# A change to a kernel

A Trainium2 kernel in Tile. Each change is traced through the code before it is run; then its result is given, and at the end why.

## The inputs

From the reference program:

~~~python
D_MODEL = 1024
BATCH = 1
SEQ = 256
DEPTH = 2
GRID_W = 64
CTX_LEN = 256
N_MIXERS = 3
N_MOD = 9
D_FF = 2816
MACARON_W = 0.5
NORM_EPS = 1e-6
NEG_INF = -1e9
DA_HEADS = 8
DA_HEAD_DIM = 64
DA_Q_BLOCK = 128
ROPE_BASE = 10000.0
ROPE_PAIRS = DA_HEAD_DIM // 4
NA_HEADS = 16
NA_HEAD_DIM = D_MODEL // NA_HEADS
NA_ROWS = 8
NA_COLS = 16
RW_HEAD = 64
RW_HEADS = D_MODEL // RW_HEAD
RW_DECAY_LORA = 64
RW_AAA_LORA = 64
RW_GATE_LORA = 160
RW_LN_EPS = 64e-5
RMS_EPS = 1e-6
Q_BLOCK = 128
MLA_HEADS = 4
MLA_NOPE = 64
MLA_ROPE = 32
MLA_V = 64
MLA_Q_LORA = 256
MLA_KV_LORA = 128
MLA_WIDTH = MLA_HEADS * MLA_V
ROPE_THETA = 10000.0
GDN_HEADS = 4
GDN_DK = 128
GDN_DV = 128
GDN_CONV = 4
GDN_CHUNK = 64
GDN_WIDTH = GDN_HEADS * GDN_DV
MOBA_HEADS = 4
MOBA_DH = 64
MOBA_BLOCK = 256
MOBA_TOPK = 3
MOBA_WIDTH = MOBA_HEADS * MOBA_DH
T5_BUCKETS = 32
T5_MAX_DIST = 2048
MIX_WIDTH = MLA_WIDTH + GDN_WIDTH + MOBA_WIDTH
IN_COLS = sum(IN_SIZES)
_drawn_inputs = setup_inputs
def setup_inputs(seed=0):
    out = dict(first_inputs(seed))
    for name, value in second_inputs(seed + 1).items():
        if name != "x":
            out[name + "_2"] = value
    return out
def setup_inputs(seed=0):
    import zlib
    import numpy as np
    out = dict(_drawn_inputs(seed))
    spreads = {}
    factors = {'da_subln_g': 3.15,
     'na_rpb': 5.884,
     'norm_w_2': 6.126,
     'mla_q_norm_2': 8.0,
     'mla_kv_norm_2': 8.0,
     'gdn_norm_w_2': 8.0,
     't5_table_2': 3.663,
     'final_norm_w_2': 2.808}
    for name, (base, spread) in spreads.items():
        noise = np.random.default_rng([zlib.crc32(name.encode()), seed]).standard_normal(out[name].shape)
        drawn = base * np.exp(spread * noise) if base else spread * noise
        out[name] = __import__('jax').numpy.asarray(drawn.astype(out[name].dtype))
    for name, factor in factors.items():
        out[name] = (out[name] * factor).astype(out[name].dtype)
    return out
~~~

## The kernel

This version passes the check below. Parts that the changes do not touch are left out, as marked.

~~~python
import math
from contextlib import ExitStack, contextmanager
import numpy as np
import concourse.bass as bass
import concourse.tile as tile
from concourse import mybir
import concourse._compat as _compat
def _quiet(msg, *args, **kwargs):
    pass
_compat.warn_once_per_call_stack = _quiet
_compat.log.warn_once_per_call_stack = _quiet
try:
    import concourse.bass as _b
    _b.log.warn_once_per_call_stack = _quiet
except Exception:
    pass
F = mybir.dt.float32
R = mybir.dt.float32r
AF = mybir.ActivationFunctionType
OP = mybir.AluOpType
AX = mybir.AxisListType
D = 1024
DT = 8
FT = 22
FA = 12
EPS = 1e-6
BIG = -1e30
LAM0 = 0.8 - 0.6 * math.exp(-0.3 * 0)
N_W = 8
KEEP = 2
AHEAD = 4
N_RAW = 4
SWAP = [(i + 16) % 32 for i in range(32)]
class Split:
    def __init__(self, hi, lo):
        self.hi, self.lo = hi, lo
    def at(self, f):
        return f(self.hi), f(self.lo)
class Net:
    def __init__(self, es, tc, I, O, stages=None, dump=None):
        self.tc, self.nc, self.I, self.O = tc, tc.nc, I, O
        self.stages, self.dump = stages, dump
        self.anchor = self.last_load = None
        self.cst = self.pool(es, "cst", 1)
        self.wp = self.pool(es, "wp", N_W)
        self.rawp = self.pool(es, "rawp", N_RAW)
        self.up = self.pool(es, "up", 8)
        self.yp = self.pool(es, "yp", 4)
        self.tmp = self.pool(es, "tmp", 3)
        self.col = self.pool(es, "col", 4)
        self.nps = self.pool(es, "nps", 1, space=bass.MemoryType.PSUM)
    def pool(self, es, name, bufs, **k):
        return es.enter_context(self.tc.tile_pool(name=name, bufs=bufs, reuse_waits="tile", **k))
    @contextmanager
    def psum(self, **tags):
        with ExitStack() as es:
            self.banks = self.pool(es, "ps" + "_".join(tags), 1, space=bass.MemoryType.PSUM)
            self.nbank = tags
            yield
    @contextmanager
    def space(self, name, n):
        with ExitStack() as es:
            self.bp = self.pool(es, name, n)
            yield
    def big(self, shape=(128, 1024), dt=F, tag="b"):
        return self.bp.tile(list(shape), dt, name=tag, tag=tag)
    def t2(self, shape=(128, 512), dt=F, tag="s", bufs=None):
        return self.tmp.tile(list(shape), dt, name=tag, tag=tag, bufs=bufs)
    def c4(self, shape=(128, 4, 256)):
        return self.tmp.tile(list(shape), F, name="c4", tag="c4", bufs=3)
    def r1(self, w=256):
        return self.tmp.tile([128, w], F, name=f"r{w}", tag=f"r{w}", bufs=4 if w == 256 else 2)
    def bank(self, tag, shape=(128, 512)):
        return self.banks.tile(list(shape), F, name=tag, tag=tag, bufs=self.nbank[tag])
    def small(self, w, tag):
        return self.col.tile([128, w], F, name=tag, tag=tag)
    def const(self, shape, name, tag=None):
        return self.cst.tile(list(shape), F, name=name, tag=tag or name)
    def weight(self, src, w=1024):
        nc = self.nc
        raw = self.raw(src, w)
        s = Split(*[self.wp.tile([128, 1024], R, name="w", tag="w") for _ in range(2)])
        self.split(raw[:, :w], s.hi[:, :w], s.lo[:, :w])
        return s
    def raw_tile(self, tag="raw", bufs=None):
        return (self.rawp if tag == "raw" else self.cbp).tile([128, 1024], F, name=tag, tag=tag, bufs=bufs)
    def raw(self, src, w=1024, tag="raw", bufs=None):
        raw = self.raw_tile(tag, bufs)
        self.last_load = self.nc.sync.dma_start(raw[:, :w], src).ins.name
        return raw
    def split(self, x, hi, lo):
        self.nc.scalar.activation(hi, x, AF.Copy)
        self.anchor = self.nc.vector.tensor_tensor(lo, x, hi.bitcast(F), op=OP.subtract).ins.name
    def mm(self, out, lhsT, rhs, start, stop, bank=None):
        mm = self.nc.tensor.matmul
        if bank is None:
            return mm(out, lhsT, rhs, start=start, stop=stop)
        n = bank.get("groups", 0)
        if n:
            bank["done"] = bank.get("done", 0) + bool(stop)
            ins = mm(out, lhsT, rhs, start=start and "first" not in bank, stop=stop and bank["done"] == n)
            if start:
                if "first" in bank:
                    self.after(ins, bank["first"])
                else:
                    bank["first"] = ins.ins.name
            if stop:
                for name in bank.setdefault("ends", []):
                    self.after(ins, name)
                bank["ends"].append(ins.ins.name)
        else:
            ins = mm(out, lhsT, rhs, start=start, stop=stop)
            if start and "last" in bank:
                self.after(ins, bank["last"])
            bank["last"] = ins.ins.name
        return ins
    def after(self, ins, name):
        self.tc.add_manual_dep(ins.ins, name, mybir.DependencyInfo(
            mybir.DependencyClass.NoSync, mybir.DependencyReason.DATA), reason="order")
    def mm3(self, outs, stat, movs, start, stop, banks=None):
        sh, sl = stat
        banks = banks or [None] * len(outs)
        for o, (mh, ml), b in zip(outs, movs, banks):
            self.mm(o, sh, mh, start, False, b)
            self.mm(o, sh, ml, False, False, b)
        for o, (mh, ml), b in zip(outs, movs, banks):
            self.mm(o, sl, mh, False, stop, b)
    def transpose(self, out, x):
        self.nc.tensor.transpose(out, x, self.ident)
    def setup(self):
        nc, I = self.nc, self.I
        self.ones = self.const([128, 128], "ones")
# ... lines 133 to 143 left out
    def load_x(self):
        self.nc.sync.dma_start(self.h[:, :, 0:256], self.I["xT"])
    def load_rest(self):
        nc, I = self.nc, self.I
        ins = nc.sync.dma_start(self.h[:, :, 256:512], I["cT"])
        if self.last_load:
            self.after(ins, self.last_load)
        nc.sync.dma_start(self.n2, I["n2"])
        nc.sync.dma_start(self.ng[1], I["ng"][1])
        nc.sync.dma_start(self.adab[1], I["adab"][1])
    def ada_first(self):
        nc, I = self.nc, self.I
        self.last_load = None
        p = [self.bank("ac") for _ in range(2)]
        shift = self.ada_chunks(0, [0])
# ... lines 159 to 181 left out
    def ada_chunks(self, l, mods):
# ... lines 183 to 185 left out
        def one(m, t):
            n = (m if l else max(m - 1, 0)) * DT + t
            nh = 2 if (l == 0 or m < 5) else 1
            def f():
                w = self.raw(src[n], tag="ra", bufs=2)
                for j in range(nh):
                    junk = w if j == nh - 1 else self.c4().rearrange("p a b -> p (a b)")
                    ins = nc.vector.scalar_tensor_tensor(junk, w, 1.0, self.cb[:, j], op0=OP.mult, op1=OP.mult,
                                                         accum_out=self.mod[l][:, m, t, j:j + 1])
                    if self.anchor:
                        self.after(ins, self.anchor)
            return f
        def bias(m):
            nh = 2 if (l == 0 or m < 5) else 1
            def f():
                nc.vector.tensor_tensor(
                    self.mod[l][:, m, :, :nh], self.mod[l][:, m, :, :nh],
                    self.adab[l][:, m].unsqueeze(2).broadcast_to([128, DT, nh]), op=OP.add)
            return f
# ... lines 205 to 207 left out
    def spread(self, thunks, steps):
        thunks = list(thunks)
        done = 0
        for i in range(steps):
            want = -(-(i + 1) * len(thunks) // steps)
            while done < min(want, len(thunks)):
                thunks[done]()
                done += 1
            yield
        while True:
            yield
    def pre_cols(self, l, which, j):
        a = self.const([128, DT], f"pa{l}{which}{j}", tag=f"pa{which}{j}")
        self.nc.vector.scalar_tensor_tensor(a, self.mod[l][:, 3 * which + 1, :, j], 1.0, self.ng[l][:, 2 * which],
                                            op0=OP.add, op1=OP.mult)
        return a, self.mod[l][:, 3 * which, :, j]
    def post_cols(self, l, which, factor, j):
        a = self.const([128, DT], f"po{l}{which}{j}", tag=f"po{which}{j}")
        self.nc.vector.scalar_tensor_tensor(a, self.mod[l][:, 3 * which + 2, :, j], factor,
                                            self.ng[l][:, 2 * which + 1], op0=OP.mult, op1=OP.mult)
        return a
    def rstd(self, ss, n):
        nc = self.nc
        ss = ss if isinstance(ss, list) else [ss]
        w = ss[0].shape[-1]
        p = self.nps.tile([128, 512], F, name="n", tag="n")[:, :w]
        for i, x in enumerate(ss):
            self.mm(p, self.ones, x, i == 0, i == len(ss) - 1)
        r, v = self.r1(w), ss[-1]
        nc.scalar.activation(r, p, AF.Abs_reciprocal_sqrt, bias=self.eps, scale=1.0 / n)
        nc.vector.scalar_tensor_tensor(v, p, EPS * n, r, op0=OP.add, op1=OP.mult)
        nc.vector.scalar_tensor_tensor(v, v, -0.5 / n, r, op0=OP.mult, op1=OP.mult)
        nc.vector.scalar_tensor_tensor(r, v, 1.5, r, op0=OP.add, op1=OP.mult)
        return r
    def square(self, x, w=256):
        s = self.r1(w)
        self.nc.scalar.activation(s, x, AF.Square)
        return s
    def sumsq4(self, x):
        nc = self.nc
        s = self.c4()
        nc.scalar.activation(s, x, AF.Square)
        nc.vector.tensor_tensor(s[:, 0:2], s[:, 0:2], s[:, 2:4], op=OP.add)
        nc.vector.tensor_tensor(s[:, 0], s[:, 0], s[:, 1], op=OP.add)
        return s[:, 0]
    def hs(self, j, b):
        return self.h[:, 4 * b:4 * b + 4, 256 * j:256 * j + 256]
    def add_normed(self, y, cols, j):
        nc = self.nc
        ss = []
        for b in range(2):
            self.table(y[b][:, 0, 0:1])
            ss.append(self.sumsq4(y[b]))
            for t in range(4):
                k = 4 * b + t
                nc.scalar.activation(y[b][:, t], y[b][:, t], AF.Copy, scale=cols[:, k:k + 1])
        r = self.rstd(ss, D).unsqueeze(1).broadcast_to([128, 4, 256])
        last = None
        for b in range(2):
            ins = nc.vector.tensor_tensor(y[b], y[b], r, op=OP.mult)
            if last:
                self.after(ins, last)
            hh = self.hs(j, b)
            last = nc.vector.tensor_tensor(hh, hh, y[b], op=OP.add).ins.name
    def table(self, x):
        self.nc.scalar.activation(self.col.tile([128, 1], F, name="tb", tag="tb", bufs=1), x, AF.Abs_reciprocal_sqrt)
    def new_u(self, n=2):
        g = 4 // n
        t = lambda: self.up.tile([128, g, 256 * n], R, name="u", tag="u")
        return g, [Split(t(), t()) for _ in range(DT // g)]
    @staticmethod
    def us(u, k, c0, c1):
        g, ts = u
        s = ts[k // g]
        return s.hi[:, k % g, c0:c1], s.lo[:, k % g, c0:c1]
    def norm_r(self, j):
        r = self.rstd([self.sumsq4(self.hs(j, b)) for b in range(2)], D)
        return r.unsqueeze(1).broadcast_to([128, 4, 256])
    def normed(self, u, cols, shift, j, r=None, dve=False):
        nc = self.nc
        r = self.norm_r(j) if r is None else r
        g, ts = u
        c = slice(256 * j, 256 * j + 256)
        for b in range(2):
            x = self.c4()
            nc.vector.tensor_tensor(x, self.hs(j, b), r, op=OP.mult)
            for t in range(4):
                k = 4 * b + t
                if dve:
                    nc.vector.tensor_scalar(x[:, t], x[:, t], cols[:, k:k + 1], shift[:, k:k + 1], op0=OP.mult,
                                            op1=OP.add)
                else:
                    nc.scalar.activation(x[:, t], x[:, t], AF.Identity, scale=cols[:, k:k + 1],
                                         bias=0.0 if shift is None else shift[:, k:k + 1])
                if t % g == g - 1:
                    s = ts[k // g]
                    self.split(x[:, t + 1 - g:t + 1], s.hi[:, :, c], s.lo[:, :, c])
    def scaled(self, cols):
        nc = self.nc
        u = self.new_u(1)
        ss = []
        for b in range(2):
            ss.append(self.sumsq4(self.hs(0, b)))
            for t in range(4):
                k = 4 * b + t
                hi, lo = self.us(u, k, 0, 256)
                h = self.hs(0, b)[:, t]
                nc.scalar.activation(hi, h, AF.Copy, scale=cols[:, k:k + 1])
                nc.vector.scalar_tensor_tensor(lo, h, cols[:, k:k + 1], hi.bitcast(F), op0=OP.mult, op1=OP.subtract)
        r = self.rstd(ss, D)
        p, bank = self.nps.tile([128, 512], F, name="n", tag="n"), {}
        for t in range(2):
            self.mm(p[:, t:t + 1], r[0:1, t * 128:t * 128 + 128], self.ones[0:1, 0:1], True, True, bank)
        rk = self.bp.tile([128, 256], F, name="rk", tag="rk", bufs=1)
        rc = self.const([128, 2], "rc")
        nc.vector.tensor_copy(rk, r)
        nc.vector.tensor_copy(rc, p[:, 0:2])
        return u, rk, rc
    def ffn(self, n, u, halves, mid, xdone, extra=()):
        nc, I = self.nc, self.I
        extra = self.spread(extra, 2 * (FT - AHEAD) + 12)
        g = {}
        width = 256 * halves
        def gat(f, c0, c1):
            s = g[f // 2]
            return s.hi[:, f % 2, c0:c1], s.lo[:, f % 2, c0:c1]
        def part(f, ws, c0, c1):
            w = c1 - c0
            if w == 512:
                (pa, pb), ab = [self.bank("ab") for _ in range(2)], None
            else:
                p = self.bank("ab", (128, 2, 256))
                pa, pb, ab = p[:, 0], p[:, 1], {}
            for p, wt in zip((pa, pb), ws):
                for k in range(DT):
                    self.mm3([p], wt.at(lambda x: x[:, k * 128:(k + 1) * 128]), [self.us(u, k, c0, c1)],
                             k == 0, k == DT - 1, [ab])
            if f // 2 not in g:
                g[f // 2] = Split(*[self.big((128, 2, 512), R) for _ in range(2)])
            s = self.t2()[:, :w]
            nc.scalar.activation(s, pa, AF.Silu)
            nc.vector.tensor_tensor(s, s, pb, op=OP.mult)
            self.split(s, *gat(f, c0, c1))
        fin = lambda f: [self.weight(I["fin"][n, 2 * f + i]) for i in range(2)]
        fout = lambda dh, fp: self.weight(I["fout"][n, dh, fp])
        y = [[self.yp.tile([128, 4, 256], F, name="y", tag="y") for _ in range(2)] for _ in range(halves)]
        def into(w, fp, outs, banks, js, first, last):
            for f2 in range(2):
                f = 2 * fp + f2
                for m in range(4):
                    self.mm3([outs(m, j) for j in js], w.at(lambda x: x[:, f2 * 512 + m * 128:f2 * 512 + (m + 1) * 128]),
                             [gat(f, *j) for j in js], f == first, f == last, [banks(m, j) for j in js])
        with self.space("ffn", 12):
            f0 = 0
            if halves == 2:
                ws = fin(0)
                mid()
                for f in range(AHEAD):
                    ws = fin(f) if f else ws
                    part(f, ws, 0, 256)
                f0 = AHEAD
                for f in [f0 - 1] + list(range(f0 - 1)):
                    part(f, ws if f == f0 - 1 else fin(f), 256, 512)
            def wide(f):
                ws = []
                for i in range(2):
                    ws.append(self.weight(I["fin"][n, 2 * f + i]))
                    next(extra)
                part(f, ws, 0, width)
            for f in range(f0, FA):
                wide(f)
            for dh in range(2):
# ... lines 380 to 384 left out
                for m in range(4):
                    for j in range(halves):
                        nc.scalar.activation(y[j][dh][:, m], ps[m][:, 256 * j:256 * j + 256], AF.Copy)
            for f in range(FA, FT):
                wide(f)
            fps = range(FA // 2, FT // 2)
            keep = {}
            def second(j, dh, order):
                ps = [(self.bank("ac", (128, 2, 256)), {"groups": 2}) for _ in range(2)]
                order = list(order)
                for fp in order:
                    w = keep.pop((dh, fp), None) or fout(dh, fp)
                    into(w, fp, lambda m, j: ps[m // 2][0][:, m % 2], lambda m, j: ps[m // 2][1],
                         [(256 * j, 256 * j + 256)], 2 * order[0], 2 * order[-1] + 1)
                    if j == 0 and dh == 1 and halves == 2 and fp >= FT // 2 - KEEP:
                        keep[dh, fp] = w
                for b in range(2):
                    yy = y[j][dh][:, 2 * b:2 * b + 2]
                    nc.vector.tensor_tensor(yy, yy, ps[b][0], op=OP.add)
            second(0, 0, fps)
            second(0, 1, fps)
            xdone(y[0])
            if halves == 2:
                second(1, 1, list(fps)[-KEEP:] + list(fps)[:-KEEP])
                second(1, 0, fps)
                return y[1]
    def proj(self, src, u, c0, c1, tag="ab", m=128, w=None):
        w = w or self.weight(src, 8 * m)
        p = self.bank(tag)[:m, :c1 - c0]
        for k in range(DT):
            self.mm3([p], w.at(lambda x: x[:, k * m:(k + 1) * m]), [self.us(u, k, c0, c1)], k == 0, k == DT - 1)
        return p
    def v_tiles(self, src, u, mid):
# ... lines 418 to 420 left out
        def go(tts, vh):
            ps = {tt: self.bank("ac") for tt in tts}
            first = tts[0] == 0 or vh == 0
            order = list(range(4)) if first else list(range(4 - KEEP, 4)) + list(range(4 - KEEP))
            for kc in order:
                w = keep.pop((vh, kc), None) or self.weight(src[vh, kc])
                if tts[0] == 0 and vh == 1 and kc >= 4 - KEEP:
                    keep[vh, kc] = w
                for k2 in range(2):
                    k = 2 * kc + k2
                    for tt in tts:
                        self.mm3([ps[tt]], self.us(u, k, tt * 128, tt * 128 + 128),
                                 [w.at(lambda x: x[:, k2 * 512:(k2 + 1) * 512])], k == 2 * order[0],
                                 k == 2 * order[-1] + 1)
            for tt in tts:
                if v[tt] is None:
                    v[tt] = self.yp.tile([128, 1024], F, name="v", tag="y")
                nc.scalar.activation(v[tt][:, vh * 512:(vh + 1) * 512], ps[tt], AF.Copy)
        mid()
        go((0, 1), 0)
        go((0, 1), 1)
# ... lines 442 to 444 left out
    def out_proj(self, src, o, halves, xdone):
        nc = self.nc
        y = [[None, None] for _ in range(halves)]
        keep = {}
        def steps(c, j):
            tag = "ab" if (c, j) == (0, 0) else "ac"
            pp = [(self.bank(tag, (128, 2, 256)), {"groups": 2}) for _ in range(2)]
            order = list(range(4 - KEEP, 4)) + list(range(4 - KEEP)) if (c, j) == (1, 1) else list(range(4))
            for hp in order:
                w = keep.pop((c, hp), None) or self.weight(src[c, hp])
                if halves == 2 and j == 0 and c == 1 and hp >= 4 - KEEP:
                    keep[c, hp] = w
                if hp == order[0]:
                    yield
                for h2 in range(2):
                    h = 2 * hp + h2
                    for m in range(4):
                        self.mm3([pp[m // 2][0][:, m % 2]], w.at(lambda x: x[:, h2 * 512 + m * 128:h2 * 512 + (m + 1) * 128]),
                                 [o(h, j)], h == 2 * order[0], h == 2 * order[-1] + 1, [pp[m // 2][1]])
                yield
            y[j][c] = self.yp.tile([128, 4, 256], F, name="y", tag="y")
            for b in range(2):
                nc.scalar.activation(y[j][c][:, 2 * b:2 * b + 2], pp[b][0], AF.Copy)
        def go(*a):
            for _ in steps(*a):
                pass
        first = steps(0, 0)
        def rest():
            for _ in first:
                pass
            go(1, 0)
            xdone(y[0])
            if halves == 2:
                go(1, 1)
                go(0, 1)
                return y[1]
        return first, rest
    def stack(self, q, k, tile_):
        nc = self.nc
        nq, nk = q.shape[-1], k.shape[-1]
        a, b = [self.wp.tile([128, 2, n], R, name="w", tag="w") for n in (nq, nk)]
        kl = tile_((128, nk), "kl")
        for j in range(2):
            own, other = slice(64 * j, 64 * j + 64), slice(64 - 64 * j, 128 - 64 * j)
            nc.scalar.activation(a[own, j], q[own], AF.Copy)
            nc.scalar.activation(b[own, j], k[own], AF.Copy)
            nc.vector.tensor_tensor(a[other, j], q[own], a[own, j].bitcast(F), op=OP.subtract)
            nc.vector.tensor_tensor(kl[own], k[own], b[own, j].bitcast(F), op=OP.subtract)
            nc.scalar.activation(b[other, j], k[own], AF.Copy)
        return a, b, kl
    def score(self, s, ops, j, q0, q1, k0, k1):
        a, b, kl = ops
        own = slice(64 * j, 64 * j + 64)
        self.mm(s, a[:, j, q0:q1], b[:, j, k0:k1], True, False)
        self.mm(s, a[own, j, q0:q1], kl[own, k0:k1], False, True)
    def diff_consts(self):
        nc, I = self.nc, self.I
# ... lines 502 to 515 left out
    def diff_attention(self, u, mid, xdone):
        nc, I = self.nc, self.I
        with self.space("da", 1):
# ... lines 519 to 525 left out
            def project(h):
# ... lines 527 to 530 left out
                qk = self.bp.tile([128, 2, 512], F, name="qk", tag="qk", bufs=1)
# ... lines 532 to 539 left out
                return self.stack(qk[:, 0], qk[:, 1],
                                  lambda shape, tag: self.bp.tile(list(shape), R, name=tag, tag=tag, bufs=1))
# ... lines 542 to 560 left out
            def values(h, es):
                po, pob = self.bank("ab"), {}
                for half in range(2):
                    k0, nkt = (0, 4) if half == 0 else (256, 2)
                    pT = self.bp.tile([128, nkt, 256], F, name=f"pT{half}", tag=f"pT{half}", bufs=1)
# ... lines 566 to 579 left out
                o = self.bp.tile([128, 2, 512], R, name="o", tag="o", bufs=8)
# ... lines 581 to 597 left out
    def nb_attention(self, u, mid, xdone):
        nc, I = self.nc, self.I
        with self.space("na", 1):
            tile_ = lambda shape, tag, bufs, dt=F: self.bp.tile(list(shape), dt, name=tag, tag=tag, bufs=bufs)
# ... lines 602 to 605 left out
            def project(hp):
                wq, wk = ws.pop()
                pq = self.proj(None, u, 0, 256, w=wq)
                pk = self.proj(None, u, 0, 512, w=wk)
                ws.append(weights(hp + 1))
                qk = tile_((128, 768), "qk", 1)
                nc.scalar.activation(qk[:, 0:256], pq, AF.Copy, scale=0.125)
                nc.scalar.activation(qk[:, 256:768], pk, AF.Copy)
                return self.stack(qk[:, 0:256], qk[:, 256:768], lambda shape, tag: tile_(shape, tag, 1, R))
# ... lines 615 to 673 left out
            rest()
    def softmax_small(self, rows, scale, bias, n, e):
        nc = self.nc
        mx, sm = self.small(1, "smx"), self.small(1, "ssm")
        nc.vector.tensor_tensor_reduce(e[:, :n], rows, bias, 1.0, -3e38, op0=OP.add, op1=OP.max, accum_out=mx)
        nc.vector.tensor_scalar(mx, mx, -scale, None, op0=OP.mult)
        nc.scalar.activation(e[:, :n], e[:, :n], AF.Exp, bias=mx, scale=scale, accum_out=sm)
        nc.vector.reciprocal(sm, sm)
        nc.vector.tensor_scalar(e[:, :n], e[:, :n], sm, None, op0=OP.mult)
    def causal_pair(self, q, k, v, scale, bias, gate, x):
        nc = self.nc
        pTs = []
        for j in range(2):
# ... lines 687 to 697 left out
            pT = self.bp.tile([128, 384], F, name="pT", tag="pT", bufs=2)
# ... lines 699 to 706 left out
    def second_consts(self):
        nc, I = self.nc, self.I
        c = self.bp.tile([128, 1176], F, name="c2", tag="c2", bufs=1)
# ... lines 710 to 717 left out
        self.lvl = self.bp.tile([128, 3, 128], F, name="lvl", tag="lvl", bufs=1)
        nc.sync.dma_start(self.lvl, I["lvl"])
        self.sel = self.bp.tile([128, 15, 128], F, name="sel", tag="sel", bufs=1)
# ... lines 721 to 723 left out
    def small_params(self, l):
        nc, I = self.nc, self.I
        cw = self.const([128, 12, 4], f"cw{l}")
        nc.sync.dma_start(cw, I["conv"][l])
        prm = self.const([128, 4], f"prm{l}")
        nc.sync.dma_start(prm, I["prm"][l])
        abt = self.const([128, 2, 4], f"abt{l}")
        for j, nm in enumerate(("alog", "dtb")):
            nc.sync.dma_start(abt[:, j], I[nm][l:l + 1, :].partition_broadcast(128))
        return cw, prm, abt
    def gates_product(self, l, u, rk):
        nc = self.nc
        wba = self.weight(self.I["w2ba"][l], w=64)
# ... lines 737 to 742 left out
        for tt in range(2):
# ... lines 744 to 750 left out
        beta, gg, w1, w2, xa, rw = [sc(n) for n in ("beta", "gg", "w1", "w2", "xa", "rw")]
# ... lines 752 to 755 left out
        nc.scalar.activation(w1, w1, AF.Exp, scale=-1.0)
# ... lines 757 to 759 left out
        nc.vector.tensor_scalar(w2, w1, 1.0, None, op0=OP.add)
        nc.scalar.activation(gg, w2, AF.Ln)
        nc.vector.reciprocal(rw, w2)
        nc.vector.tensor_scalar(w2, w2, 1.0, None, op0=OP.subtract)
        nc.vector.tensor_tensor(w1, w1, w2, op=OP.subtract)
# ... lines 765 to 770 left out
    def delta_rule(self, prn, cw, gates, abt, others):
        nc = self.nc
        gd = lambda shape=(128, 4, 256): self.bp.tile(list(shape), F, name="gd", tag="gd", bufs=10)
        qkv = [self.c4() for _ in range(3)]
        for i in range(12):
            xp = self.bp.tile([128, 259], F, name="xp", tag="xp", bufs=2)
# ... lines 777 to 875 left out
        for tt in range(2):
# ... lines 877 to 880 left out
        for tt in range(2):
# ... lines 882 to 887 left out
            for h in range(4):
                self.mm(b[:, h], ee[:, 4 * tt + h], vt[:, tt, h], True, True)
            nc.vector.tensor_copy(sol[:, tt], b)
        for tt in range(2):
            nc.vector.tensor_tensor(sol[:, tt], sol[:, tt], beta[:, tt].unsqueeze(2).broadcast_to(list(q4)), op=OP.mult)
        return sol, at0, at1
    def rope_pe(self, x, n):
        nc = self.nc
        x = x[64:96]
        for i in range(n):
            sh = self.r1()[64:96]
            nc.vector.stream_shuffle(sh, x[:, i], SWAP)
            nc.vector.tensor_tensor(sh, sh, self.r2[:, 1], op=OP.mult)
            nc.vector.tensor_tensor(x[:, i], x[:, i], self.r2[:, 0], op=OP.mult)
            nc.vector.tensor_tensor(x[:, i], x[:, i], sh, op=OP.add)
    def hybrid(self, l, scaled, prm3):
        nc, I = self.nc, self.I
        u, rk, rc = scaled
        cw, prm, abt = prm3
        W = I["w2"]
        def prn(i, out=None, scale=1.0, tag="pj"):
            p = self.proj(W[l, i], u, 0, 256, tag)
            out = self.r1() if out is None else out
            nc.vector.scalar_tensor_tensor(out, p, scale, rk, op0=OP.mult, op1=OP.mult)
            return out
        mt = lambda shape=(128, 4, 256): self.yp.tile(list(shape), F, name="y", tag="y")
        z = self.bp.tile([128, 4, 256], F, name="gd", tag="gd", bufs=10)
        sil = self.t2((128, 2, 256))
        def others():
            for h in range(4):
                nc.scalar.activation(z[:, h], prn(23 + h), AF.Silu)
                yield
            for i in range(2):
                nc.scalar.activation(sil[:, i], prn(19 + i), AF.Silu)
                yield
        sol, at0, at1 = self.delta_rule(prn, cw, lambda: self.gates_product(l, u, rk), abt, others())
        ys = [None] * 4
        def finish(i, x):
            if ys[i // 2] is None:
                ys[i // 2] = self.up.tile([128, 2, 2, 256], R, name="u", tag="u")
            o = ys[i // 2]
            self.split(x, o[:, 0, i % 2], o[:, 1, i % 2])
# ... lines 930 to 958 left out
        for tt in range(2):
# ... lines 960 to 971 left out
        oqk = self.bp.tile([128, 2, 2, 256], F, name="oqk", tag="oqk", bufs=1)
# ... lines 973 to 984 left out
        for tt in range(2):
# ... lines 986 to 989 left out
        for hp in range(2):
# ... lines 991 to 1002 left out
            ys[1 + hp] = self.up.tile([128, 2, 2, 256], R, name="u", tag="u")
# ... lines 1004 to 1012 left out
        pp = [[(self.bank(tag, (128, 2, 256)), {"groups": 2}) for _ in range(2)] for tag in ("pj", "gd")]
# ... lines 1014 to 1026 left out
    def save(self, name):
        if self.dump and name in self.dump:
            self.nc.sync.dma_start(self.O[name], self.h)
    def program(self):
        nc, I = self.nc, self.I
        st = self.stages
        on = lambda *s: st is None or set(s) & set(st)
        ada = lambda l, *m: self.ada_chunks(l, m)
        self.setup()
        with ExitStack() as es:
            if on("f0", "da", "f1", "l1"):
                self.first_block(es, on, ada)
            else:
                nc.sync.dma_start(self.ident, I["ident"])
                self.load_x()
                self.load_rest()
        prm = [self.small_params(l) for l in range(2)]
        self.save("d_l1")
        with self.psum(pj=2, gd=3, at=2), self.space("hy", 1):
            self.second_consts()
            cols = [self.n2[:, l] for l in range(3)]
            if on("s"):
                for l in range(2):
                    self.hybrid(l, self.scaled(cols[l]), prm[l])
                    self.save(f"d_s{l}")
            r = self.norm_r(0)
            for b in range(2):
                x = self.c4()
                nc.vector.tensor_tensor(x, self.hs(0, b), r, op=OP.mult)
                for t in range(4):
                    k = 4 * b + t
                    nc.scalar.activation(x[:, t], x[:, t], AF.Copy, scale=cols[2][:, k:k + 1])
                nc.sync.dma_start(self.O["out"][:, 4 * b:4 * b + 4], x)
    def first_block(self, es, on, ada):
        nc, I = self.nc, self.I
        self.cbp = self.pool(es, "cbp", 1)
        cb = self.cb = self.cbp.tile([128, 2, D], F, name="cb", tag="cb")
        self.ccs = self.const([128, DT, 2], "ccs")
        nc.scalar.activation(self.ccs, self.cc, AF.Silu)
        def rest():
            self.load_rest()
            self.diff_consts()
        with self.psum(ab=3, ac=4):
            row = self.c4((128, 2, 512))
            nc.sync.dma_start(row[:2], I["cb"].rearrange("j (a n) -> j a n", a=2))
            sel = self.c4((128, 2, 512))
            nc.sync.dma_start(sel[:2, 0, :256], I["sel"])
            for j in range(2):
                for i in range(2):
                    b = self.bank("ac")
                    self.mm(b, sel[:2, 0, 128 * j:128 * j + 128], row[:2, i], True, True)
                    nc.scalar.activation(cb[:, j, 512 * i:512 * i + 512], b, AF.Silu)
            r = self.ada_first()
            if not on("f0"):
                rest()
            def link(u, y, j, post, pre, r=None):
                if y is not None:
                    l, which, factor = post
                    self.add_normed(y, self.post_cols(l, which, factor, j), j)
                if pre is not None:
                    self.normed(u, *self.pre_cols(*pre, j), j, r, y is None)
            seq = []
            if on("f0"):
                seq.append(("f0", 0, 0, 0.5, 2, lambda *a: self.ffn(0, a[0], 2, a[1], a[2], ada(0, 2, 3, 4, 5, 6, 7))))
            if on("da"):
                if not on("f0"):
                    for f in ada(0, 2, 3, 4, 5, 6, 7):
                        f()
                seq.append(("da", 0, 1, 1.0, 2, lambda *a: self.diff_attention(*a)))
            if on("f1"):
                if not on("da"):
                    for f in ada(0, 6, 7):
                        f()
                seq.append(("f1", 0, 2, 0.5, 2,
                            lambda *a: self.ffn(1, a[0], 2, a[1], a[2], ada(0, 8) + ada(1, 0, 1, 2, 3, 4))))
            if on("l1"):
                if not on("f1"):
                    for f in ada(1, 0, 1, 2, 3, 4):
                        f()
                seq.append(("l1f0", 1, 0, 0.5, 2, lambda *a: self.ffn(2, a[0], 2, a[1], a[2], ada(1, 5, 6, 7, 8))))
                seq.append(("na", 1, 1, 1.0, 1, lambda *a: self.nb_attention(a[0], a[1], a[2])))
                seq.append(("l1", 1, 2, 0.5, 1, lambda *a: self.ffn(3, a[0], 1, a[1], a[2])))
            state = {"y": None, "post": None}
            u = self.new_u()
            link(u, None, 0, None, seq[0][1:3], r)
            yc = None
            post = None
            for i, (name, l, which, factor, halves, run) in enumerate(seq):
                nxt = seq[i + 1] if i + 1 < len(seq) else None
                box = {}
                def mid(u=u, yc=yc, post=post, l=l, which=which, name=name):
                    if name == "f0":
                        rest()
                    link(u, yc, 1, post, (l, which))
                def xdone(y, l=l, which=which, factor=factor, nxt=nxt, box=box):
                    if nxt:
                        box["u"] = self.new_u()
                        link(box["u"], y, 0, (l, which, factor), nxt[1:3])
                    else:
                        link(None, y, 0, (l, which, factor), None)
                yc = run(u, mid, xdone)
                post = (l, which, factor)
                u = box.get("u")
            if yc is not None:
                link(None, yc, 1, post, None)
def build(tc, I, O, stages=None, dump=None):
    with ExitStack() as es:
        Net(es, tc, I, O, stages, dump).program()
def _t5_buckets():
    n = np.arange(256)
    nf = np.maximum(n, 1).astype(np.float32)
    large = 16 + (np.log(nf / np.float32(16)) / np.float32(math.log(2048 / 16)) * np.float32(16)).astype(np.int32)
    return np.where(n < 16, n, np.minimum(large, 31))
# ... lines 1140 to 1172 left out
def layout(v):
    ca = np.ascontiguousarray
    fm = lambda a: ca(a.T.reshape(DT, 128, -1).transpose(1, 0, 2))
    cols = lambda a: ca(np.moveaxis(a.reshape(a.shape[:-1] + (-1, 128)), -1, 0))
    op = lambda w: ca(w.reshape(4, 2, 128, 2, 512).transpose(3, 0, 2, 1, 4)).reshape(2, 4, 128, 1024)
    A = dict(_constants())
# ... lines 1179 to 1194 left out
        qk = w[:, :2048].reshape(DT, 128, 2, 8, 128)
# ... lines 1196 to 1240 left out
def kernel(**inputs):
# ... lines 1242 to 1246 left out
    I = {k[3:]: nc.dram_tensor(k, a.shape, mybir.dt.from_np(a.dtype), kind="ExternalInput").ap()
         for k, a in arrays.items()}
    O = {"out": nc.dram_tensor("out", (128, DT, 256), F, kind="ExternalOutput").ap()}
# ... lines 1250 to 1255 left out
~~~

## The check

Each version is built for the chip and then run in the instruction-level simulator with its race detector on. The run must end, and the outputs must be finite and agree with the reference within bounds. A version can fail by a data race, a semaphore race, a deadlock, NaN or inf, wrong values, a read of memory that it has not written, or a refusal by the build. The simulator fills memory that was never written with NaN and refuses most reads of bytes that still belong to an earlier tile. Tile gives a tile its slot at its first write; tiles of one tag take their slots in the order in which the code first writes them, while other ready work may be reordered; a deadlock over slots is found when the kernel is built. The race detector takes semaphore waits and drains, with what follows from them, as order. Queue order serves between TensorE's matmuls and transposes, except in the row-tile case below; on another engine it does not order a compute instruction's write after an earlier compute instruction's read, whatever the distance. It also counts as data races, when nothing orders them, two engines on one PSUM bank and 32-partition quadrant, reads included; two matmuls from different row tiles of one tiling mode into one bank and quadrant; and two Pool instructions in which different Q7 cores both read or both write the same 16 partitions, the cores being counted from each operand's start partition. A wait on an engine's compute instruction covers its earlier compute instructions. Most reads of SBUF or PSUM bytes last written under another tensor's name are refused, padding included.

## Change 1, to the kernel above

~~~diff
--- before.py
+++ after.py
@@ -36,6 +36,30 @@
         self.hi, self.lo = hi, lo
     def at(self, f):
         return f(self.hi), f(self.lo)
+class Sums:
+    def __init__(self, net, direct=False):
+        self.net, self.direct, self.n, self.acc = net, direct, 0, None
+    def add(self, x):
+        net = self.net
+        tt = lambda a, b: net.nc.vector.tensor_tensor(a, a, b, op=OP.add)
+        s = net.r1(512).rearrange("p (a b) -> p a b", a=2)
+        net.nc.scalar.activation(s, x, AF.Square)
+        self.n += 1
+        if self.direct:
+            if self.n == 1:
+                self.acc = net.nps.tile([128, 512], F, name="n", tag="n")[:, :256]
+            for t in range(2):
+                net.mm(self.acc, net.ones, s[:, t], self.n + t == 1, self.n + t == 5)
+        elif self.n == 1:
+            self.acc = s
+        elif self.n < 4:
+            tt(self.acc, s)
+        else:
+            for x in (self.acc, s):
+                tt(x[:, 0], x[:, 1])
+            self.acc = [self.acc[:, 0], s[:, 0]]
+    def rstd(self):
+        return self.net.rstd(None, D, self.acc) if self.direct else self.net.rstd(self.acc, D)
 class Net:
     def __init__(self, es, tc, I, O, stages=None, dump=None):
         self.tc, self.nc, self.I, self.O = tc, tc.nc, I, O
@@ -226,14 +250,18 @@
         self.nc.vector.scalar_tensor_tensor(a, self.mod[l][:, 3 * which + 2, :, j], factor,
                                             self.ng[l][:, 2 * which + 1], op0=OP.mult, op1=OP.mult)
         return a
-    def rstd(self, ss, n):
-        nc = self.nc
-        ss = ss if isinstance(ss, list) else [ss]
-        w = ss[0].shape[-1]
-        p = self.nps.tile([128, 512], F, name="n", tag="n")[:, :w]
-        for i, x in enumerate(ss):
-            self.mm(p, self.ones, x, i == 0, i == len(ss) - 1)
-        r, v = self.r1(w), ss[-1]
+    def rstd(self, ss, n, p=None):
+        nc = self.nc
+        if p is None:
+            ss = ss if isinstance(ss, list) else [ss]
+            w = ss[0].shape[-1]
+            p = self.nps.tile([128, 512], F, name="n", tag="n")[:, :w]
+            for i, x in enumerate(ss):
+                self.mm(p, self.ones, x, i == 0, i == len(ss) - 1)
+            v = ss[-1]
+        else:
+            v = self.r1(p.shape[-1])
+        r = self.r1(p.shape[-1])
         nc.scalar.activation(r, p, AF.Abs_reciprocal_sqrt, bias=self.eps, scale=1.0 / n)
         nc.vector.scalar_tensor_tensor(v, p, EPS * n, r, op0=OP.add, op1=OP.mult)
         nc.vector.scalar_tensor_tensor(v, v, -0.5 / n, r, op0=OP.mult, op1=OP.mult)
@@ -243,32 +271,20 @@
         s = self.r1(w)
         self.nc.scalar.activation(s, x, AF.Square)
         return s
-    def sumsq4(self, x):
-        nc = self.nc
-        s = self.c4()
-        nc.scalar.activation(s, x, AF.Square)
-        nc.vector.tensor_tensor(s[:, 0:2], s[:, 0:2], s[:, 2:4], op=OP.add)
-        nc.vector.tensor_tensor(s[:, 0], s[:, 0], s[:, 1], op=OP.add)
-        return s[:, 0]
-    def hs(self, j, b):
-        return self.h[:, 4 * b:4 * b + 4, 256 * j:256 * j + 256]
-    def add_normed(self, y, cols, j):
-        nc = self.nc
-        ss = []
-        for b in range(2):
-            self.table(y[b][:, 0, 0:1])
-            ss.append(self.sumsq4(y[b]))
-            for t in range(4):
-                k = 4 * b + t
-                nc.scalar.activation(y[b][:, t], y[b][:, t], AF.Copy, scale=cols[:, k:k + 1])
-        r = self.rstd(ss, D).unsqueeze(1).broadcast_to([128, 4, 256])
+    def hs(self, j, b, n=4):
+        return self.h[:, n * b:n * b + n, 256 * j:256 * j + 256]
+    def add_normed(self, y, r, cols, j):
+        nc = self.nc
         last = None
-        for b in range(2):
-            ins = nc.vector.tensor_tensor(y[b], y[b], r, op=OP.mult)
-            if last:
-                self.after(ins, last)
-            hh = self.hs(j, b)
-            last = nc.vector.tensor_tensor(hh, hh, y[b], op=OP.add).ins.name
+        for b in range(4):
+            yy = y[b // 2][:, 2 * (b % 2):2 * (b % 2) + 2]
+            for t in range(2):
+                k = 2 * b + t
+                ins = nc.vector.scalar_tensor_tensor(yy[:, t], yy[:, t], cols[:, k:k + 1], r, op0=OP.mult, op1=OP.mult)
+                if last:
+                    self.after(ins, last)
+            hh = self.hs(j, b, 2)
+            last = nc.vector.tensor_tensor(hh, hh, yy, op=OP.add).ins.name
     def table(self, x):
         self.nc.scalar.activation(self.col.tile([128, 1], F, name="tb", tag="tb", bufs=1), x, AF.Abs_reciprocal_sqrt)
     def new_u(self, n=2):
@@ -281,72 +297,87 @@
         s = ts[k // g]
         return s.hi[:, k % g, c0:c1], s.lo[:, k % g, c0:c1]
     def norm_r(self, j):
-        r = self.rstd([self.sumsq4(self.hs(j, b)) for b in range(2)], D)
-        return r.unsqueeze(1).broadcast_to([128, 4, 256])
+        ss = Sums(self)
+        for b in range(4):
+            ss.add(self.hs(j, b, 2))
+        return ss.rstd()
     def normed(self, u, cols, shift, j, r=None, dve=False):
         nc = self.nc
         r = self.norm_r(j) if r is None else r
         g, ts = u
         c = slice(256 * j, 256 * j + 256)
-        for b in range(2):
-            x = self.c4()
-            nc.vector.tensor_tensor(x, self.hs(j, b), r, op=OP.mult)
-            for t in range(4):
-                k = 4 * b + t
+        for b in range(4):
+            x = self.t2((128, 2, 256))
+            nc.vector.tensor_tensor(x, self.hs(j, b, 2), r.unsqueeze(1).broadcast_to([128, 2, 256]), op=OP.mult)
+            for t in range(2):
+                k = 2 * b + t
                 if dve:
                     nc.vector.tensor_scalar(x[:, t], x[:, t], cols[:, k:k + 1], shift[:, k:k + 1], op0=OP.mult,
                                             op1=OP.add)
                 else:
-                    nc.scalar.activation(x[:, t], x[:, t], AF.Identity, scale=cols[:, k:k + 1],
-                                         bias=0.0 if shift is None else shift[:, k:k + 1])
-                if t % g == g - 1:
-                    s = ts[k // g]
-                    self.split(x[:, t + 1 - g:t + 1], s.hi[:, :, c], s.lo[:, :, c])
-    def scaled(self, cols):
-        nc = self.nc
-        u = self.new_u(1)
-        ss = []
-        for b in range(2):
-            ss.append(self.sumsq4(self.hs(0, b)))
-            for t in range(4):
-                k = 4 * b + t
+                    nc.scalar.activation(x[:, t], x[:, t], AF.Identity, scale=cols[:, k:k + 1], bias=shift[:, k:k + 1])
+            self.split(x, ts[b].hi[:, :, c], ts[b].lo[:, :, c])
+    def scaled(self, cols, shift=None):
+        nc = self.nc
+        u = self.new_u(1 if shift is None else 2)
+        if shift is not None:
+            for b, s in enumerate(u[1]):
+                self.split(shift[:, 2 * b:2 * b + 2].unsqueeze(2).broadcast_to([128, 2, 2]), s.hi[:, :, 256:258],
+                           s.lo[:, :, 256:258])
+        ss = Sums(self, True)
+        for b in range(4):
+            for t in range(2):
+                k = 2 * b + t
                 hi, lo = self.us(u, k, 0, 256)
-                h = self.hs(0, b)[:, t]
+                h = self.h[:, k, 0:256]
                 nc.scalar.activation(hi, h, AF.Copy, scale=cols[:, k:k + 1])
                 nc.vector.scalar_tensor_tensor(lo, h, cols[:, k:k + 1], hi.bitcast(F), op0=OP.mult, op1=OP.subtract)
-        r = self.rstd(ss, D)
+            ss.add(self.hs(0, b, 2))
+        return u, ss.rstd()
+    def columns(self, r):
         p, bank = self.nps.tile([128, 512], F, name="n", tag="n"), {}
         for t in range(2):
             self.mm(p[:, t:t + 1], r[0:1, t * 128:t * 128 + 128], self.ones[0:1, 0:1], True, True, bank)
-        rk = self.bp.tile([128, 256], F, name="rk", tag="rk", bufs=1)
         rc = self.const([128, 2], "rc")
-        nc.vector.tensor_copy(rk, r)
-        nc.vector.tensor_copy(rc, p[:, 0:2])
-        return u, rk, rc
-    def ffn(self, n, u, halves, mid, xdone, extra=()):
+        self.nc.vector.tensor_copy(rc, p[:, 0:2])
+        return rc
+    def ffn(self, n, u, halves, mid, xdone, extra=(), r=None):
         nc, I = self.nc, self.I
         extra = self.spread(extra, 2 * (FT - AHEAD) + 12)
         g = {}
         width = 256 * halves
+        ss = [Sums(self, halves == 1) for _ in range(halves)]
         def gat(f, c0, c1):
             s = g[f // 2]
             return s.hi[:, f % 2, c0:c1], s.lo[:, f % 2, c0:c1]
         def part(f, ws, c0, c1):
             w = c1 - c0
-            if w == 512:
+            if w == 512 or r is not None:
                 (pa, pb), ab = [self.bank("ab") for _ in range(2)], None
             else:
                 p = self.bank("ab", (128, 2, 256))
                 pa, pb, ab = p[:, 0], p[:, 1], {}
-            for p, wt in zip((pa, pb), ws):
-                for k in range(DT):
-                    self.mm3([p], wt.at(lambda x: x[:, k * 128:(k + 1) * 128]), [self.us(u, k, c0, c1)],
-                             k == 0, k == DT - 1, [ab])
+            w2 = w if r is None else w + 2
+            for k, p, wt in [(k, *x) for x in zip((pa, pb), ws) for k in range(DT)] if r is None else \
+                    [(k, *x) for k in range(DT) for x in zip((pa, pb), ws)]:
+                self.mm3([p[:, :w2]], wt.at(lambda x: x[:, k * 128:(k + 1) * 128]), [self.us(u, k, c0, c0 + w2)],
+                         k == 0, k == DT - 1, [ab])
             if f // 2 not in g:
                 g[f // 2] = Split(*[self.big((128, 2, 512), R) for _ in range(2)])
-            s = self.t2()[:, :w]
-            nc.scalar.activation(s, pa, AF.Silu)
-            nc.vector.tensor_tensor(s, s, pb, op=OP.mult)
+            s = self.t2()
+            if r is None:
+                s = s[:, :w]
+                nc.scalar.activation(s, pa, AF.Silu)
+                nc.vector.tensor_tensor(s, s, pb, op=OP.mult)
+            else:
+                a, b, ca, cb = s[:, :w], self.r1(), s[:, w:w + 1], s[:, w + 1:w + 2]
+                nc.vector.tensor_tensor(a, pa[:, :w], r, op=OP.mult)
+                nc.vector.tensor_copy(ca, pa[:, w:w + 1])
+                nc.scalar.activation(a, a, AF.Silu, bias=ca)
+                nc.vector.tensor_tensor(b, pb[:, :w], r, op=OP.mult)
+                nc.vector.tensor_copy(cb, pb[:, w:w + 1])
+                s = a
+                nc.vector.scalar_tensor_tensor(s, b, cb, a, op0=OP.add, op1=OP.mult)
             self.split(s, *gat(f, c0, c1))
         fin = lambda f: [self.weight(I["fin"][n, 2 * f + i]) for i in range(2)]
         fout = lambda dh, fp: self.weight(I["fout"][n, dh, fp])
@@ -401,13 +432,16 @@
                 for b in range(2):
                     yy = y[j][dh][:, 2 * b:2 * b + 2]
                     nc.vector.tensor_tensor(yy, yy, ps[b][0], op=OP.add)
+                    if b == 0:
+                        self.table(yy[:, 0, 0:1])
+                    ss[j].add(yy)
             second(0, 0, fps)
             second(0, 1, fps)
-            xdone(y[0])
+            xdone((y[0], ss[0]))
             if halves == 2:
                 second(1, 1, list(fps)[-KEEP:] + list(fps)[:-KEEP])
                 second(1, 0, fps)
-                return y[1]
+                return y[1], ss[1]
     def proj(self, src, u, c0, c1, tag="ab", m=128, w=None):
         w = w or self.weight(src, 8 * m)
         p = self.bank(tag)[:m, :c1 - c0]
@@ -445,6 +479,7 @@
     def out_proj(self, src, o, halves, xdone):
         nc = self.nc
         y = [[None, None] for _ in range(halves)]
+        ss = [Sums(self, halves == 1) for _ in range(halves)]
         keep = {}
         def steps(c, j):
             tag = "ab" if (c, j) == (0, 0) else "ac"
@@ -464,6 +499,9 @@
                 yield
             y[j][c] = self.yp.tile([128, 4, 256], F, name="y", tag="y")
             for b in range(2):
+                if b == 0:
+                    self.table(pp[b][0][:, 0, 0:1])
+                ss[j].add(pp[b][0])
                 nc.scalar.activation(y[j][c][:, 2 * b:2 * b + 2], pp[b][0], AF.Copy)
         def go(*a):
             for _ in steps(*a):
@@ -473,11 +511,11 @@
             for _ in first:
                 pass
             go(1, 0)
-            xdone(y[0])
+            xdone((y[0], ss[0]))
             if halves == 2:
                 go(1, 1)
                 go(0, 1)
-                return y[1]
+                return y[1], ss[1]
         return first, rest
     def stack(self, q, k, tile_):
         nc = self.nc
@@ -902,7 +940,10 @@
             nc.vector.tensor_tensor(x[:, i], x[:, i], sh, op=OP.add)
     def hybrid(self, l, scaled, prm3):
         nc, I = self.nc, self.I
-        u, rk, rc = scaled
+        u, r = scaled
+        rc = self.columns(r)
+        rk = self.bp.tile([128, 256], F, name="rk", tag="rk", bufs=1)
+        nc.vector.tensor_copy(rk, r)
         cw, prm, abt = prm3
         W = I["w2"]
         def prn(i, out=None, scale=1.0, tag="pj"):
@@ -1049,14 +1090,17 @@
                 for l in range(2):
                     self.hybrid(l, self.scaled(cols[l]), prm[l])
                     self.save(f"d_s{l}")
-            r = self.norm_r(0)
-            for b in range(2):
-                x = self.c4()
-                nc.vector.tensor_tensor(x, self.hs(0, b), r, op=OP.mult)
-                for t in range(4):
-                    k = 4 * b + t
-                    nc.scalar.activation(x[:, t], x[:, t], AF.Copy, scale=cols[2][:, k:k + 1])
-                nc.sync.dma_start(self.O["out"][:, 4 * b:4 * b + 4], x)
+            ss = Sums(self, True)
+            for b in range(4):
+                ss.add(self.hs(0, b, 2))
+            r = ss.rstd()
+            for b in range(4):
+                x = self.t2((128, 2, 256))
+                for t in range(2):
+                    k = 2 * b + t
+                    nc.vector.scalar_tensor_tensor(x[:, t], self.h[:, k, 0:256], cols[2][:, k:k + 1], r, op0=OP.mult,
+                                                   op1=OP.mult)
+                nc.sync.dma_start(self.O["out"][:, 2 * b:2 * b + 2], x)
     def first_block(self, es, on, ada):
         nc, I = self.nc, self.I
         self.cbp = self.pool(es, "cbp", 1)
@@ -1082,7 +1126,10 @@
             def link(u, y, j, post, pre, r=None):
                 if y is not None:
                     l, which, factor = post
-                    self.add_normed(y, self.post_cols(l, which, factor, j), j)
+                    a = self.post_cols(l, which, factor, j)
+                    y, ss = y
+                    self.add_normed(y, ss.rstd(), a, j)
+                    y = 0
                 if pre is not None:
                     self.normed(u, *self.pre_cols(*pre, j), j, r, y is None)
             seq = []
@@ -1105,7 +1152,7 @@
                         f()
                 seq.append(("l1f0", 1, 0, 0.5, 2, lambda *a: self.ffn(2, a[0], 2, a[1], a[2], ada(1, 5, 6, 7, 8))))
                 seq.append(("na", 1, 1, 1.0, 1, lambda *a: self.nb_attention(a[0], a[1], a[2])))
-                seq.append(("l1", 1, 2, 0.5, 1, lambda *a: self.ffn(3, a[0], 1, a[1], a[2])))
+                seq.append(("l1", 1, 2, 0.5, 1, lambda *a: self.ffn(3, a[0][0], 1, a[1], a[2], (), a[0][1])))
             state = {"y": None, "post": None}
             u = self.new_u()
             link(u, None, 0, None, seq[0][1:3], r)
@@ -1119,7 +1166,10 @@
                         rest()
                     link(u, yc, 1, post, (l, which))
                 def xdone(y, l=l, which=which, factor=factor, nxt=nxt, box=box):
-                    if nxt:
+                    if nxt and nxt[4] == 1 and nxt[0] != "na":
+                        link(None, y, 0, (l, which, factor), None)
+                        box["u"] = self.scaled(*self.pre_cols(*nxt[1:3], 0))
+                    elif nxt:
                         box["u"] = self.new_u()
                         link(box["u"], y, 0, (l, which, factor), nxt[1:3])
                     else:
~~~

### Trace

1. Hunks in order.
   - `Sums`: running sum of squares over four `[128,2,256]` pieces. It uses tag `r512` (2 slots), and in direct mode the PSUM tag `n` (1 bank).
   - `rstd`: optional ready-made `p`; then `v` is a new `r256` tile.
   - `sumsq4` is removed; `hs` takes a block count.
   - `add_normed`: takes `r`, works in four blocks, fuses scale and `r` on VectorE.
   - `norm_r`, `normed`: two-block pieces, tag `s` (3 slots) in place of `c4`.
   - `scaled`: optional shift in columns 256:258; `columns` split off.
   - `ffn`: late-normalised path when `r` is given, tags `ab`, `s`, `r256`; sums taken in `second`.
   - `out_proj`: sums taken from PSUM `pp`.
   - `hybrid`, `program`, `link`, `seq`, `xdone`: plumbing and the output loop.

2. Direct flags: `self.n + t == 1` and `self.n + t == 5`, with `n` raised before. Piece 1 gives 1 (start), 2. Piece 2 gives 2, 3. Piece 3 gives 3, 4. Piece 4 gives 4, 5 (stop). There is one start and one stop over eight matmuls into the same 256 columns. The Trainium skill's PSUM page says that a `first_mm` write clears the bits and that later writes without it add where the bits are set. Nothing else enters that bank while the tile lives, provided that no other `n` tile is needed meanwhile.

3. Can another `n` tile be demanded between piece 1 and `rstd`, with one slot? Direct cases: `scaled` is contiguous. The output loop is contiguous. `ffn` with `halves == 1` never calls `mid`, and between `second(0,0)` and `xdone` nothing takes another `n` tile. `out_proj` with `halves == 1` begins adding after its last head pair, which needs every `o(h, j)`; after that come `go(1,0)` and `xdone`. `columns` takes its tile after `rstd` has read `p`. All uses are sequential, so no cyclic demand appears in the printed code.

4. Non-direct: `self.acc = s` holds one `r512` slot; pieces 2 and 3 pass through the other; piece 4 stays in it. Both slots are then held until `rstd`. For the second half, `ss[1]` is returned and consumed in the next `mid`. Would an `r512` tile be wanted before? The next `ffn` does `ws = fin(0)` and then `mid()`; `v_tiles` calls `mid()` ahead of `go`. `link` evaluates `ss.rstd()` in `add_normed` before `normed` calls `norm_r`, whose own `Sums` takes `r512`. In the first-half `xdone`, `ss[0]` is likewise spent before `norm_r`, and `ss[1]` has not started. Parts of `diff_attention` and `nb_attention` are left out, so their lines ahead of `mid` stay unchecked.

5. Arithmetic: acc is s1+s2+s3, folded to one half; s4 is folded separately; `rstd` adds the two through `ones`. `w = ss[0].shape[-1]` is 256, and `v = ss[-1]` is overwritten after the matmul that reads it. This equals the sum over 1024 features.

6. `rstd` with `p`: `ss` is None but unused. `r` is written by the activation from PSUM, `v` by the next VectorE instruction before it is read. Each VectorE instruction has at most one PSUM input (`p` with `r`). Legal.

7. `add_normed`: b=0 takes `y[0][:, 0:2]` with k=0,1; b=1 takes `y[0][:, 2:4]` with k=2,3; b=3 takes `y[1][:, 2:4]` with k=6,7. `hs(j, b, 2)` is rows 2b:2b+2, matching. In-place output and input coincide exactly. The Square on ScalarE reads the `yy` that VectorE later overwrites; Tile tracks that write-after-read. The `after` edges point to earlier instructions only.

8. `normed`: `new_u()` gives g=2 and four splits, so `ts[b]` fits b=0..3 with `[128,2,256]`. `r` now must be `[128,256]`; `norm_r` returns that. The first `r` comes from `ada_first`, whose return line is left out, so its shape is not seen. The `dve` argument is `y is None`; the new `y = 0` keeps it False after a post step, as before.

9. `scaled` with shift: `new_u(2)` makes eight `[128,2,512]` tiles in eight `u` slots. The `na` tiles end with its projections, before `rest()` reaches `xdone`. `shift[:, 2b:2b+2]` expands to `[128,2,2]` and fills 256:258; `us(u, k, 0, 256)` fills 0:256. `part` reads 0:258, all written under the same tile; 258:512 is never read.

10. Unpacking: `pre_cols` returns two values, matching `scaled(cols, shift)`, which returns `(u, r)`. The `l1` lambda passes `a[0][0]` and `a[0][1]`. The branch `nxt[4] == 1 and nxt[0] != "na"` holds only for `l1`, so `na` still gets a normal `u`. `l1` has shift `mod[1][:, 6, :, 0]`; `ada(1, 5, 6, 7, 8)` writes `:nh` with nh=1, so column 0 is written.

11. Late normalisation: `pa[:, :256]` is W·(cols·h), column 256 is W·shift. `a = silu(pa*r + ca)`, then `(b + cb)*a` with `b = pb*r`. That is algebraically the old Silu(gate)·up. `ca` and `cb` sit at columns 256 and 257 of the 512-wide `s`, outside `a`. Output 258 floats is 1032 bytes, within one 2 KiB bank.

12. Interleaving k over `pa` and `pb`: they are separate `ab` banks, so one start does not clear the other's bits. The condition `r is not None` forces the separate pair with `ab = None`; `mm3` receives `[None]` and `mm` issues plainly. Two of three `ab` slots per part allow progress: the next part's first bank takes the third and its second waits for the previous readers. Both weights occupy four of eight `w` slots.

13. Question: does the long-lived `r` stall `r256`, with four slots? `r` is held for all 22 parts while each takes `b = self.r1()`. If slots were reused in strict turn, a later `b` would wait on `r`, whose release follows the last part. Tile allocates from a pool of free slots, so `b` circulates through the other three. At the end `rstd` needs two more, after the last part has released `r`. No cycle.

14. `s` tag: one tile per part, three slots, released by the split. `sil` in `hybrid` holds one, but the added lines there use none. The output loop takes four in turn, each released by its DMA out.

15. `out_proj`: `table`, Square and Copy all read `pp[b][0]` on ScalarE, so one engine reads that bank; PE wrote it earlier and Tile waits. `y` is still written by Copy before `add_normed`. In `second`, the Square follows the VectorE add of the same `yy`. `table` output is never read; its input is ordinary data, as in the old function.

16. `hybrid`: `columns(r)` uses row 0 of `r`, all rows being equal through `ones`. Two starts share one bank at separate columns; neither accumulates, so cleared bits do no harm. `rk` and `rc` keep their tags and single slots; layer 1 waits for layer 0's readers.

17. Weighing: no certain fault is found. The riskiest new access is the held `r` against tag `r256`, closed by free-pool slot allocation and `bufs=4 if w == 256`. Next is the read of columns 256:258, closed by the shift split in `scaled`. Remaining doubt lies in left-out `ada_first` and attention lines. The forecast is that the version runs to its end with matching values.

Verdict before the run: it passes the check (chance of passing: 83 in 100).

### Result

The version passed the check.

## Why change 1 passed

A near version deadlocked:

~~~text
DeadlockException: Deadlock detected!
Tile ra_6526 (needed by I-6527, InstDMACopy from kernel.py::113) is waiting for a slot of tag 'ra' (without tag= or offset=, a tile's tag is its name) of pool 'cbp' (bufs=2); all of that tag's slots are held by ra_6510, ra_6515.
Tile r512_4066 (needed by I-4069, InstTensorScalarPtr from kernel.py::265) is waiting for a slot of tag 'r512' (without tag= or offset=, a tile's tag is its name) of pool 'tmp' (bufs=2); all of that tag's slots are held by r512_4064, r512_4067.
[cut]
~~~

From that version to this one:

~~~diff
--- before.py
+++ after.py
@@ -60,5 +60,5 @@
             self.acc = [self.acc[:, 0], s[:, 0]]
     def rstd(self):
-        return self.net.rstd(self.acc, D)
+        return self.net.rstd(None, D, self.acc) if self.direct else self.net.rstd(self.acc, D)
 class Net:
     def __init__(self, es, tc, I, O, stages=None, dump=None):
@@ -251,7 +251,8 @@
                                             self.ng[l][:, 2 * which + 1], op0=OP.mult, op1=OP.mult)
         return a
-    def rstd(self, ss, n):
-        nc = self.nc
-        if isinstance(ss, list):
+    def rstd(self, ss, n, p=None):
+        nc = self.nc
+        if p is None:
+            ss = ss if isinstance(ss, list) else [ss]
             w = ss[0].shape[-1]
             p = self.nps.tile([128, 512], F, name="n", tag="n")[:, :w]
@@ -260,5 +261,5 @@
             v = ss[-1]
         else:
-            p, v = ss, self.r1(ss.shape[-1])
+            v = self.r1(p.shape[-1])
         r = self.r1(p.shape[-1])
         nc.scalar.activation(r, p, AF.Abs_reciprocal_sqrt, bias=self.eps, scale=1.0 / n)
@@ -940,6 +941,8 @@
     def hybrid(self, l, scaled, prm3):
         nc, I = self.nc, self.I
-        u, rk = scaled
-        rc = self.columns(rk)
+        u, r = scaled
+        rc = self.columns(r)
+        rk = self.bp.tile([128, 256], F, name="rk", tag="rk", bufs=1)
+        nc.vector.tensor_copy(rk, r)
         cw, prm, abt = prm3
         W = I["w2"]
~~~

The easiest place to break was `rstd`, now entered with a finished PSUM sum or SBUF squares. `if p is None:` with `ss = ss if isinstance(ss, list) else [ss]` keeps them apart: a bare tile still goes through the `ones` matmul, then `v = ss[-1]` reuses it, so a 512-wide call needs two `r512` tiles. `r1` gives that tag two slots.

The near version chose by `if isinstance(ss, list):`, so a bare SBUF tile fell into `p, v = ss, self.r1(ss.shape[-1])`. That call needs input, `r` and `v`: three tiles. The activation writes `r` first, then `v` needs a slot while the input and `r` are still to be read. The message fits: r512_4066 (likely `v`), needed by I-4069, waits while r512_4064 (likely the input) and r512_4067 (likely `r`) hold both slots. The caller is in left-out lines. The `ra` wait is likely a consequence, through the `anchor` edges.

The deciding rule, slots given at first write, comes from the checker's description; that both slots are still held comes from the message. Had it built, the skipped `ones` sum would likely have given wrong values (not run).

On a chip. No chip run of this version is shown, and a pass in the simulator leaves that open.

The trace in hindsight. The forecast was right. Steps 3 and 4 did most for the verdict: slots of `n` and `r512` are spent before the next demand. The gap is that steps 5 and 6 follow only a list and a given `p`; the bare-tile call, where the near version broke, is never tested. Step 17 ranked the held `r` in `r256` as riskiest instead. Steps 4, 8 and 9 rest partly on left-out lines (`ada_first`, the attention bodies). The pass settles the shape of the first `r`, the `r512` demand before `mid`, and the release of the `u` slots.

To carry over. When a helper gains a second input form, check that every old call form, a bare tile included, still takes its old branch. Then count the tiles of each tag that one call holds at once, in first-write order, against `bufs`.
